# A change to a kernel

A Trainium2 kernel in raw Bass. Each change is traced through the code before it is run; then its result is given, and at the end why.

## The inputs

From the reference program:

~~~python
D_MODEL = 1024
BATCH = 1
SEQ = 512
DEPTH = 2
GRID_W = 64
CTX_LEN = 256
CONV_DIM = 512
CONV_K = 31
ML_HEADS = 4
ML_HEAD_DIM = 128
ML_DIM = ML_HEADS * ML_HEAD_DIM
ML_CHUNK = 128
MLA_HEADS = 8
QK_NOPE = 64
QK_ROPE = 32
V_HEAD = 64
Q_LORA = 768
KV_LORA = 256
ROPE_THETA = 10000.0
ROPE_FREQ = QK_ROPE // 4
MLA_SCALE = (QK_NOPE + QK_ROPE) ** -0.5
Q_BLOCK = 128
D_FF = 4 * D_MODEL
N_BRANCH = 3
LN_EPS = 1e-5
COLS = (2 * CONV_DIM, 3 * ML_DIM, ML_DIM, 4 * ML_HEADS, Q_LORA, KV_LORA, QK_ROPE, N_BRANCH * D_MODEL)
IN_SPLITS = tuple(int(s) for s in np.cumsum(COLS)[:-1])
N_IN = int(sum(COLS))
OFF_GIF = COLS[0] + COLS[1] + COLS[2]
DEPTH_2 = 1
PLE_DIM = 256
D_MIX = D_MODEL
W_GRP = D_MIX // 4
N_HEADS_GRP = 4
HEAD_DIM = W_GRP // N_HEADS_GRP
GMLP_CHUNK = 128
RGLRU_CONV = 4
RGLRU_C = 8.0
HGRN_CHUNK = 64
POOL_WINDOWS = (2, 4, 8, 16)
D_FF_2 = 2816
FFN_CONV = 3
EPS = 1e-6
COLS_A = 2 * W_GRP
COLS_B = 2 * W_GRP
COLS_C = 4 * W_GRP
COLS_D = W_GRP
OFF_B = COLS_A
def setup_inputs(seed=0):
    out = dict(first_inputs(seed))
    for name, value in second_inputs(seed + 1).items():
        if name != "x":
            out[name + "_2"] = value
    return out
def setup_inputs(seed=0):
    import zlib
    import numpy as np
    out = dict(_drawn_inputs(seed))
    spreads = {}
    factors = {'ctx': 6.951,
     'c_ctx': 6.052,
     'b_mod': 5.621,
     'b_dw': 8.0,
     'conv_norm_g': 8.0,
     'conv_norm_b': 8.0,
     'mlstm_norm_g': 8.0,
     'q_norm_g': 8.0,
     'w_uq': 8.0,
     'kv_norm_g': 8.0,
     'w_ukv': 3.712,
     'w_mla_out': 3.668,
     'b_out': 8.0,
     'b1': 8.0,
     'b2': 8.0,
     'norm1_g_2': 3.866,
     'a_ln_g_2': 128.163,
     'a_ln_b_2': 125.559,
     'b_ba_2': 154.335,
     'b_bx_2': 58.915,
     'c_norm_g_2': 86.627,
     'norm2_g_2': 13.272,
     'ffn_conv_b_2': 13.236,
     'norm3_g_2': 200.0,
     'final_g_2': 24.188,
     'a_bs_2': 17.13,
     'b_conv_b_2': 20.849,
     'd_scale_2': 13.355,
     'p_2': 8.0,
     'w_pe_2': 8.0,
     'w_pg_2': 8.0}
    for name, (base, spread) in spreads.items():
        noise = np.random.default_rng([zlib.crc32(name.encode()), seed]).standard_normal(out[name].shape)
        drawn = base * np.exp(spread * noise) if base else spread * noise
        out[name] = jnp.asarray(drawn.astype(out[name].dtype))
    for name, factor in factors.items():
        out[name] = (out[name] * factor).astype(out[name].dtype)
    return out
~~~

## The kernel

This version passes the check below. Parts that the changes do not touch are left out, as marked.

~~~python
from contextlib import ExitStack
import numpy as np
import concourse.bass as bass
from concourse import mybir
F32 = mybir.dt.float32
F32R = mybir.dt.float32r
I32 = mybir.dt.int32
ALU = mybir.AluOpType
ACT = mybir.ActivationFunctionType
AX = mybir.AxisListType
P = 128
D = 1024
KT = D // P
TX, TC = 512, 256
T = TX + TC
NTX, NT = TX // P, T // P
DEPTH = 2
ALPHA = (2 * DEPTH) ** 0.25
# ... lines 19 to 22 left out
MLA_HEADS, NOPE, ROPE, VH = 8, 64, 32, 64
PAIRS = MLA_HEADS // 2
# ... lines 25 to 34 left out
GROUP = P
SLOT = KT * GROUP
# ... lines 37 to 40 left out
LEAD = 2
# ... lines 42 to 45 left out
        self.sem, self.before = sem, 0
    def at(self, k):
        return self.before + k
# ... lines 49 to 51 left out
    def __init__(self, name, first, groups, loads, body, split, split_first, looped, kts=None):
        self.kts = kts or [KT] * body
        self.name, self.first, self.groups, self.loads, self.body = name, first, groups, loads, body
# ... lines 55 to 78 left out
        axis, half, k = d // (2 * f), d // f % 2, d % f
# ... lines 80 to 132 left out
        for name, src, at in tile:
# ... lines 134 to 139 left out
    first = a["w_mod"][0][:, 0:2 * D].reshape(KT, P, 2, KT, P).transpose(3, 1, 0, 2, 4)
# ... lines 141 to 152 left out
def plan_weights(core, a):
    runs, core.runs = [], {}
    def add(name, groups, loads, body=4, split=True, looped=True, kts=None):
        before = runs[-1] if runs else None
# ... lines 157 to 161 left out
        core.runs[name] = run
# ... lines 163 to 220 left out
    core.run_list = runs
    core.n_groups = runs[-1].first + runs[-1].groups
# ... lines 223 to 251 left out
    core.loaded = max(core.loaded, min(upto, core.n_groups))
# ... lines 253 to 266 left out
    at = order.index(q) - LEAD
    if isinstance(i, int) and i == 0 and at < 0:
        split = [r.first + g for r in core.run_list for g in range(r.groups) if r.split[g % r.body]]
        at = split.index(run.first + q) - LEAD
# ... lines 271 to 303 left out
def bodies(eng, n, before=0):
# ... lines 305 to 312 left out
    at = order.index(q) + LEAD
# ... lines 314 to 325 left out
def gemm(core, f, width=T):
    return bank(core, 2 * f, width)
def product(core, pe, run, i, q, use, f, high, low, kts=KT, width=T, first=True, last=True, m=P, ready=None, cuts=None, between=None, late=0, ks=None, done=True):
# ... lines 329 to 340 left out
        for a, b, at in cuts:
# ... lines 342 to 345 left out
        for a, b, at in cuts:
# ... lines 347 to 355 left out
        mm = with_low(k)
    for k in later:
        with_high(k)
        mm = with_low(k)
    if done:
        mm.then_inc((core.weights_used if done is True else done).sem, 1)
def paired_products(core, pe, run, q, use, f, high, low, ready, width=T, cuts=None, between=None):
# ... lines 363 to 368 left out
        for a, b, at in cuts:
# ... lines 370 to 373 left out
        for a, b, at in cuts:
# ... lines 375 to 384 left out
        mm = with_low(0, k)
# ... lines 386 to 391 left out
        if between is not None and k in between:
# ... lines 393 to 395 left out
        mm = with_low(1, k)
# ... lines 397 to 431 left out
        mm = part(0, 0, k, low, last=(k == KT - 1))
# ... lines 433 to 436 left out
        mm = part(1, 1, k, high, last=(k == behind - 1))
# ... lines 438 to 447 left out
def view(core, at, n, width=T):
    return core.arena[:, at:at + n * width].rearrange("p (f t) -> p f t", t=width)
A_QT, A_KT, A_VA, A_SIGO = 0, 3072, 6144, 9240
A_CONV = 12312
ARENA = 16452
R_CQ, R_CKV, R_GIF, RANKS = 0, 6 * T, 8 * T, 9 * T
# ... lines 454 to 468 left out
def col(core, name, k=0, n=1):
    return core.vec[:, core.cols[name] + k:core.cols[name] + k + n]
class FirstModulation:
    def __init__(self, core, a, near):
        self.core, self.source = core, a["first_modulation"]
# ... lines 474 to 476 left out
        self.sums = bank(core, 7, 4 * KT)
# ... lines 478 to 496 left out
    def turn_rows(self, pe, m):
        pe.wait_ge(self.copied.sem, self.copied.at(m + 1))
        pe.wait_ge(self.ready.sem, self.ready.at(m + 1))
        pe.matmul(self.sums[:, 4 * m:4 * m + 4], self.rows[:, m], self.pick, start=True, stop=True).then_inc(self.turned.sem, 1)
# ... lines 501 to 520 left out
    core.tokens_in = [core.flag(f"tokens_loaded{k}") for k in range(KT)]
    core.constants_in, core.vectors_in, cond_in = (core.flag(n + "_loaded") for n in ("constants", "vectors", "conditions"))
    core.cleared, cond_ready = core.flag("rows_cleared"), core.flag("conditions_ready")
    first = core.first = FirstModulation(core, a, near)
# ... lines 525 to 579 left out
        mm = pe.matmul(sums[:, 4 * pair:4 * pair + 4], rows(pair), core.cond_pick, start=True, stop=True)
# ... lines 581 to 587 left out
    for at in (8, 32):
# ... lines 589 to 595 left out
        self.core, self.high, self.low = core, high, low
# ... lines 597 to 629 left out
class Modulated(Features):
# ... lines 631 to 636 left out
    def make_high(self, act, tiles=range(KT), free=None):
        for k in tiles:
            if free is not None:
                free(k)
            for j, a, b in self.spans:
                ins = act.activation(self.high[:, k, a:b], self.core.x[:, k, a:b], ACT.Identity, scale=self.scale(k, j),
                                     bias=self.shift(k, j))
            ins.then_inc(self.high_made.sem, 1)
            if k in self.act_tiles:
                self.wait(act, k - 2)
                for j, a, b in self.spans:
                    ins = act.activation(self.tmp[:, k % 2, a:b], self.core.x[:, k, a:b], ACT.Identity, scale=self.scale(k, j),
                                         bias=self.shift(k, j))
                ins.then_inc(self.made_by_act.sem, 1)
    def make_low(self, dve, tiles=range(KT), free=None):
        for k in range(tiles[0], tiles[-1] + 2):
            if k in tiles and k not in self.act_tiles:
                if k >= 2:
                    self.wait(dve, k - 2)
                for j, a, b in self.spans:
                    ins = dve.tensor_scalar(self.tmp[:, k % 2, a:b], self.core.x[:, k, a:b], self.scale(k, j),
                                            self.shift(k, j), ALU.mult, ALU.add)
                ins.then_inc(self.made.sem, 1)
            if k > tiles[0]:
                self.low_part(dve, k - 1, free)
    def make_low_in_turn(self, dve, k):
        if k >= 2:
            self.wait(dve, k - 2)
        for j, a, b in self.spans:
            ins = dve.tensor_scalar(self.tmp[:, k % 2, a:b], self.core.x[:, k, a:b], self.scale(k, j), self.shift(k, j), ALU.mult,
                                    ALU.add)
        ins.then_inc(self.made.sem, 1)
# ... lines 669 to 694 left out
        mm = pe.matmul(out[:, a:b], core.ones[rows, :], partial[rows, a:b], start=True, stop=True)
# ... lines 696 to 702 left out
        self.rd, self.both = [slice(0, 4), slice(32, 36)], slice(0, 36)
GATES = T + 272
def project_stage(core, l, seam=None):
    nc, both = core.nc, l == 0
# ... lines 707 to 733 left out
        core.u.modulate(l, 0, 1, T, tmp, act_tiles=())
# ... lines 735 to 745 left out
    def _(sp):
        sp.wait_ge(used.sem, core.runs[f"conv{l}"].first + (2 if seam is None else 0))
# ... lines 748 to 822 left out
    def _(act):
# ... lines 824 to 854 left out
        for n, (name, g) in enumerate(order):
# ... lines 856 to 900 left out
            elif (name, g) == ("o", 3):
# ... lines 902 to 905 left out
                for j, (_, _, w, _, _) in enumerate(norms):
                    act.wait_ge(logged.sem, logged.at(j + 1))
                    act.activation(rstd[:, j, 0:w], rstd[:, j, 0:w], ACT.Exp, scale=-0.5).then_inc(rstd_step.sem, 1)
            if n == order.index(("o", 3)) + gates_after:
# ... lines 910 to 912 left out
                act.activation(logsig, logsig, ACT.Exp, scale=-1.0).then_inc(gate_step.sem, 1)
                act.wait_ge(gate_step.sem, gate_step.at(2))
                act.activation(logsig, logsig, ACT.Ln, bias=1.0).then_inc(gate_step.sem, 1)
            if (name, g) == ("qkv", 6):
                for step, k in enumerate((F_, B_, W_)):
                    act.wait_ge(args_ready.sem, args_ready.at(2 * step + 2))
                    act.activation(rows[gates.both, k, :], rows[gates.both, k, :], ACT.Exp).then_inc(row_exp.sem, 1)
                act.wait_ge(args_ready.sem, args_ready.at(8))
                act.activation(gates.mrow[gates.both, 6:12], gates.mrow[gates.both, 6:12], ACT.Exp).then_inc(row_exp.sem, 1)
# ... lines 922 to 929 left out
    def _(dve):
# ... lines 931 to 970 left out
        def gate_rows():
            maximum, mrow, rd, both_rows = gates.maximum, gates.mrow, gates.rd, gates.both
            step = [0]
            def row(ins):
                step[0] += 1
                ins.then_inc(row_step.sem, 1)
# ... lines 977 to 1009 left out
            args = lambda ins: ins.then_inc(args_ready.sem, 2)
# ... lines 1011 to 1070 left out
class SquareSum:
    def __init__(self, core, dve, tmp):
        self.nc, self.dve, self.tmp, self.total, self.step = core.nc, dve, tmp, core.square_sum, core.flag("square_step")
        self.nc.vector.memset(self.total, 0.0).then_inc(self.step.sem, 1)
    def add(self, x, n, before=0):
        self.dve.wait_ge(self.step.sem, self.step.at(2 * n + 1) + 2 * before)
        self.nc.vector.tensor_tensor(self.tmp, x, x, ALU.mult).then_inc(self.step.sem, 1)
        self.dve.wait_ge(self.step.sem, self.step.at(2 * n + 2) + 2 * before)
        self.nc.vector.tensor_tensor(self.total, self.total, self.tmp, ALU.add).then_inc(self.step.sem, 1)
class TokenScale:
    def __init__(self, core, rstd, half, squares, count=D, name="token"):
        self.core, self.rstd, self.half, self.squares, self.count = core, rstd, half, squares, count
        self.summed, self.logged, self.step = (core.flag(f"{name}_{n}") for n in ("summed", "logged", "step"))
    def sum(self, pe):
        total = self.core.flag("square_step")
        pe.wait_ge(total.sem, total.at(0))
        pe.matmul(self.squares, self.core.ones, self.core.square_sum, start=True, stop=True).then_inc(self.summed.sem, 1)
    def first_guess(self, act):
# ... lines 1089 to 1091 left out
        act.activation(self.rstd, self.rstd, ACT.Exp, scale=-0.5).then_inc(self.step.sem, 1)
# ... lines 1093 to 1106 left out
class Turning:
    def __init__(self, core, l):
        self.core, self.kt, self.va, self.gates = core, view(core, A_KT, 4), va_view(core), Gates(core)
# ... lines 1110 to 1120 left out
        copied, at = (self.s["k_copied"], i) if i < self.early else (self.s["v_copied"], 4)
# ... lines 1122 to 1133 left out
    def values(self, pe, h):
# ... lines 1135 to 1144 left out
        both = self.gates.both
# ... lines 1146 to 1152 left out
        both = self.gates.both
        self.core.nc.vector.tensor_copy(self.core.round_ones[both, :], self.core.ones[both, :]).then_inc(self.s["picks_ready"].sem, 1)
    def keep_totals(self, out, recip, recip_ctx):
        p = PAIRS - 1
# ... lines 1157 to 1162 left out
    def divide(self, pool, ctx):
        pool.wait_ge(self.s["inverted"].sem, self.s["inverted"].at(self.parts if ctx else 4))
        result, by = self.quotients[ctx]
        self.core.nc.gpsimd.tensor_tensor(result, result, by, ALU.mult).then_inc(self.s["divided"].sem, 1)
# ... lines 1167 to 1169 left out
def attention_stage(core, l):
    nc, both = core.nc, l == 0
# ... lines 1172 to 1174 left out
    kr_and_one, one_row = core.ranks[NOPE:QH + 1, R_GIF:R_GIF + T], core.ranks[QH:QH + 1, R_GIF:R_GIF + T]
    keys_of = [core.free[:, h * T:(h + 1) * T] for h in range(MLA_HEADS)]
    queries = [core.free[:, at:at + PAIRS * T].rearrange("p (f t) -> p f t", t=T) for at in (F_MLA, 8 * T)]
# ... lines 1178 to 1184 stand in the diff
    first, second = core.parts
    in_first_pair = [[first[:, j, :] for j in range(2)], [second[:, 0, :], core.query_part]]
    round_keys, round_queries = ([in_first_pair[kind] if p == 2 else in_ring[kind] for p in range(PAIRS)] for kind in range(2))
    in_parts = [p > 0 for p in range(PAIRS)]
    low_keys = [[first[:, 2 * p + j, :] for j in range(2)] for p in range(PAIRS)]
    low_queries = [[second[:, (PAIRS, 0)[j] + p, :] for j in range(2)] for p in range(PAIRS)]
# ... lines 1191 to 1194 left out
    recip_ctx = core.rope[:, 2 * TC:3 * TC]
    small_max = core.conv[:, SPARE + TX + P:SPARE + TX + P + 40]
    row_gap, last_totals = 32, bank(core, 6, TC)
# ... lines 1198 to 1200 left out
    s = {n: core.flag("at_" + n) for n in (
        "projected", "kr_step", "kr_rotated", "one_ready", "kr_copied", "raw_copied", "rope_step", "q_rotated", "even_copied", "odd_copied",
        "v_copied", "v_copied_by_act", "rounded", "rough_scored", "max_ready", "rows_turned", "rows_copied", "odd_rows_copied", "scored", "exp_ready",
        "added", "attended", "totaled", "result_copied", "totals_copied", "inverted", "divided", "query_low", "key_low")}
    roughs, scores, result, totals = [gemm(core, n) for n in range(2)], [bank(core, 6 + j, TX) for j in range(2)], bank(core, 4, TX), bank(core, 5, TX)
    ctx_results, rows = [bank(core, 4 if p + 1 < PAIRS else 0, TC) for p in range(PAIRS)], [bank(core, 3, TX), bank(core, 2, TX)]
# ... lines 1207 to 1215 left out
    last_use = {"qr0": ("rope", 0), "qr1": ("rope", 1), f"v{NT - 1}": ("kv", 1)} | {f"qn{p}": ("nope", p) for p in range(PAIRS)}
# ... lines 1217 to 1228 left out
    items = NT + 1 if both else NT
    steps_of = [(p, i) for p in range(PAIRS) for i in range(items)]
    units = [(j, r) for j in range(2) for r in range(NTX)] + ([(j, NTX) for j in range(2)] if both else [])
    units_of = {1: (0, 1), 2: (2, None), 3: (3, 4), 4: (5, None), 5: (6, 7), 6: (8, 9)} if both else {i: (2 * i - 2, 2 * i - 1) for i in range(1, 5)}
    row_sets, closings = (2, 2) if both else (1, 1)
    adds_of_pair = 2 * (items - 1)
    def unit_at(p, i, j):
        return units_of.get(i, (None, None))[j] if p + 1 < PAIRS else None
    def rough_at(p, u):
        return roughs[u % 2 if p else 0]
    def adds_until(p, i, j):
        return p * adds_of_pair + 2 * (max(i, 1) - 1) + j + 1
# ... lines 1241 to 1246 stand in the diff
    max_row = lambda p, j, a, b: (round_queries[p][j] if in_parts[p] else queries[j][:, p, :])[QH:QH + 1, a:b]
    inverse_at = {0: [(0, 0)], 2: [(0, 1)], 4: [(1, 0)]} if both else {1: [(0, 0)], 3: [(0, 1)]}
# ... lines 1249 to 1252 left out
    last_of = lambda p, ctx: p * items + (NT if ctx else NT - 1)
# ... lines 1254 to 1259 left out
    def _(pe):
# ... lines 1261 to 1307 left out
        def unit(p, u):
            j, r = units[u]
            n = p * len(units) + u
            if r in (0, NTX):
                pe.wait_ge(s["rounded"].sem, s["rounded"].at(4 * p + (2 * j + 2 if p else j + 3)))
            if n:
                pe.wait_ge(s["max_ready"].sem, s["max_ready"].at(n - 1 if p and u else n))
            if both and p and u == 1:
                for copied in (s["rows_copied"], s["odd_rows_copied"]):
                    pe.wait_ge(copied.sem, copied.at(row_sets * p))
            rough = rough_at(p, u)
            if r < NTX:
                for a, b in parts(T):
                    mm = pe.matmul(rough[:, a:b], round_queries[p][j][0:QH, r * P:(r + 1) * P], round_keys[p][j][0:QH, a:b],
                                   start=True, stop=True, skip_group_check=True)
            else:
                for c in range(NT - NTX):
                    mm = pe.matmul(rough[:, c * TC:(c + 1) * TC], round_queries[p][j][0:QH, TX + c * P:TX + (c + 1) * P],
                                   round_keys[p][j][0:QH, TX:T], start=True, stop=True, skip_group_check=True)
            mm.then_inc(s["rough_scored"].sem, 1)
        def turn_rows(p, ctx):
            pe.wait_ge(s["max_ready"].sem, s["max_ready"].at((p + 1) * len(units) if ctx else p * len(units) + 2 * NTX))
            for r in range(NTX, NT) if ctx else range(NTX):
                at = (r - NTX if ctx else r) * P
                mm = pe.matmul(rows[ctx][ctx * 64:ctx * 64 + row_gap + 1, at:at + P], small_max[:, r:r + row_gap + 1], core.ident,
                               start=True, stop=True, skip_group_check=True)
            mm.then_inc(s["rows_turned"].sem, 1)
# ... lines 1335 to 1380 left out
        def score(g, j):
            p, i = steps_of[g]
            if g:
                pe.wait_ge(s["exp_ready"].sem, s["exp_ready"].at(2 * g - 1 + j))
# ... lines 1385 to 1395 left out
            if i < NT:
                mm = scored_tile(scores[j], p, j, slice(i * P, (i + 1) * P), slice(0, TX))
            else:
                pe.wait_ge(copied.sem, copied.at(row_sets * p + 2))
                for x in range(NT - NTX):
                    mm = scored_tile(scores[j][:, x * TC:(x + 1) * TC], p, j, slice(TX + x * P, TX + (x + 1) * P), slice(TX, T))
            mm.then_inc(s["scored"].sem, 1)
        def total(p, ctx):
            n = p * closings + ctx
            pe.wait_ge(s["added"].sem, s["added"].at(adds_until(p, NT if ctx else NT - 1, 1)))
            last_ctx = ctx and p + 1 == PAIRS
# ... lines 1407 to 1410 left out
            for j in range(2):
                source, to = (ctx_sums[j], last_totals if last_ctx else totals[:, 0:TC]) if ctx else (sums[j], totals)
                mm = pe.matmul(to[j * VH:(j + 1) * VH, :], core.ones[:, 0:VH], source, start=True, stop=True, skip_group_check=True)
            mm.then_inc(s["totaled"].sem, 1)
        def attend(g):
            p, i = steps_of[g]
            n = p * closings
            pe.wait_ge(s["exp_ready"].sem, s["exp_ready"].at(2 * g + 2))
            if g == 0:
                pe.wait_ge(s["v_copied"].sem, s["v_copied"].at(3))
                pe.wait_ge(s["v_copied_by_act"].sem, s["v_copied_by_act"].at(3))
            if i < NT:
# ... lines 1423 to 1429 stand in the diff
                    pe.wait_ge(s["result_copied"].sem, s["result_copied"].at(n + 1))
                else:
                    pe.wait_ge(turning.s["k_copied"].sem, turning.s["k_copied"].at(turning.early))
# ... lines 1433 to 1439 stand in the diff
            first, second = unit_at(p, i, 0), unit_at(p, i, 1)
# ... lines 1441 to 1456 stand in the diff
            elif both and i == 0 and p:
                total(p - 1, 1)
            if g in mod_steps:
                b = mod_steps.index(g)
                if b:
                    if p + 1 < PAIRS:
# ... lines 1463 to 1469 left out
            if i == 0 and both:
                turn_rows(p, 1)
            if p + 1 == PAIRS and i in turn_at:
                if i == turn_at[0]:
                    for copied in (s["rows_copied"], s["odd_rows_copied"]):
                        pe.wait_ge(copied.sem, copied.at(row_sets * PAIRS))
                turning.keys(pe, i - 1)
# ... lines 1477 to 1483 stand in the diff
    @block.scalar
    def _(act):
        def raw_queries(r):
            projected(act, f"qr{r}")
            act.activation(raw[r][:, 0:wq], spot(f"qr{r}")[:, 0:wq], ACT.Copy, scale=MLA_SCALE).then_inc(s["raw_copied"].sem, 1)
# ... lines 1489 to 1499 stand in the diff
            act.activation(round_queries[p][j][0:QH, 0:wq], queries[j][0:QH, p, 0:wq], ACT.Copy).then_inc(s["rounded"].sem, 1)
        def rounded_keys(p, j):
# ... lines 1502 to 1508 left out
        def row_copy(p, ctx):
            act.wait_ge(s["rows_turned"].sem, s["rows_turned"].at(row_sets * p + ctx + 1))
            n, lo = (TC, TX) if ctx else (TX, 0)
            act.activation(max_row(p, 0, lo, lo + n), rows[ctx][ctx * 64:ctx * 64 + 1, 0:n], ACT.Copy).then_inc(s["rows_copied"].sem, 1)
        def close_attended(p):
            act.wait_ge(s["attended"].sem, s["attended"].at(last_of(p, 0) + 1))
            act.activation(out[:, p, 0:TX], result, ACT.Copy).then_inc(s["result_copied"].sem, 1)
# ... lines 1516 to 1528 left out
        for p in range(PAIRS):
            if p == 1:
                spread_copy(2)
            elif p == 2:
# ... lines 1533 to 1536 left out
                act.activation(mean[:, 0:wz], mean[:, 0:wz], ACT.Exp, scale=-0.5).then_inc(c["step"].sem, 1)
# ... lines 1538 to 1561 left out
        for t in range(1, NT, 2):
# ... lines 1563 to 1565 left out
            act.activation(values[:, t].rearrange("p h e -> p (h e)"), v_bank(t), ACT.Copy).then_inc(s["v_copied_by_act"].sem, 1)
# ... lines 1567 to 1582 left out
        p, kept = PAIRS - 1, turning.s["tail_copied"]
        act.wait_ge(s["attended"].sem, s["attended"].at(last_of(p, 0) + 1))
        act.activation(out[:, p, 0:TX], result, ACT.Copy).then_inc(kept.sem, 1)
# ... lines 1586 to 1588 left out
        if both:
            act.wait_ge(s["attended"].sem, s["attended"].at(last_of(p, 1) + 1))
# ... lines 1591 to 1594 left out
    def _(pool):
# ... lines 1596 to 1602 left out
            if h == 4:
                pool.wait_ge(s["q_rotated"].sem, s["q_rotated"].at(2))
            nc.gpsimd.tensor_copy(keys_of[h][NOPE:QH + 1, :], kr_and_one).then_inc(s["kr_copied"].sem, 1)
# ... lines 1606 to 1622 stand in the diff
            pool.wait_ge(s["inverted"].sem, s["inverted"].at(inverses * p + 2 + ctx))
            nc.gpsimd.tensor_tensor(out[:, p, a:b], out[:, p, a:b], source, ALU.mult).then_inc(s["divided"].sem, 1)
        for g, (p, i) in enumerate(steps_of):
# ... lines 1626 to 1631 left out
    def _(dve):
        def rotate_queries(r):
# ... lines 1634 to 1638 left out
            for i in range(4):
# ... lines 1640 to 1643 left out
                ins = nc.vector.tensor_tensor(dst[:, 0:TX], raw[r][rows, 0:TX], mixed[r][rows, 0:TX], ALU.add)
            ins.then_inc(s["q_rotated"].sem, 1)
# ... lines 1646 to 1660 left out
        def row_copy(p, ctx):
            dve.wait_ge(s["rows_turned"].sem, s["rows_turned"].at(row_sets * p + ctx + 1))
            n, lo = (TC, TX) if ctx else (TX, 0)
            nc.vector.tensor_copy(max_row(p, 1, lo, lo + n), rows[ctx][ctx * 64 + 32:ctx * 64 + 33, 0:n]).then_inc(s["odd_rows_copied"].sem, 1)
# ... lines 1665 to 1672 left out
        def close_attended(p):
            width, lo, source = (TC, TX, ctx_results[p]) if both else (TX, 0, result)
            dve.wait_ge(s["attended"].sem, s["attended"].at(last_of(p, closings - 1) + 1))
# ... lines 1676 to 1720 left out
        for p in range(PAIRS):
# ... lines 1722 to 1727 left out
        for t in range(0, NT, 2):
            projected(dve, f"v{t}")
            nc.vector.tensor_copy(values[:, t].rearrange("p h e -> p (h e)"), v_bank(t)).then_inc(s["v_copied"].sem, 1)
            for u in range(t + 5, min(t + 7, len(units))):
                maximum(0, u)
        row_copy(0, 0)
        for g, (p, i) in enumerate(steps_of):
            if i == items - 1 and p + 1 < PAIRS:
                row_copy(p + 1, 0)
            first, second = unit_at(p, i, 0), unit_at(p, i, 1)
            if first is not None:
                maximum(p + 1, first)
            if i == 1 and p and not both:
                close_totals(p - 1)
            if second is not None:
                maximum(p + 1, second)
            if i == 0 and p:
                close_attended(p - 1)
# ... lines 1746 to 1749 left out
            if i == 0 and both:
                row_copy(p, 1)
            for ctx, which in (inverse_at if p + 1 < PAIRS else inverse_at_last).get(i, []) if p else []:
                invert(p - 1, ctx, which)
            for kind, j in lows_at.get(i, []) if p + 1 < PAIRS and in_parts[p + 1] else []:
                (query_low if kind == "query" else key_low)(p + 1, j)
            if p + 1 == PAIRS:
# ... lines 1757 to 1760 left out
        dve.wait_ge(s["scored"].sem, s["scored"].at(2 * len(steps_of)))
# ... lines 1762 to 1784 left out
def mlstm_stage(core, l, hidden):
    nc, both = core.nc, l == 0
# ... lines 1787 to 1795 left out
    at = R_CQ
# ... lines 1797 to 1807 left out
    at = R_GIF - 2 * 532
# ... lines 1809 to 1872 left out
    def _(pe):
# ... lines 1874 to 1899 left out
        for n, (d, c, out) in enumerate(steps):
# ... lines 1901 to 1918 left out
            if out:
# ... lines 1920 to 1925 left out
                mm.then_inc(s["attended"].sem, 1)
    @block.scalar
    def _(act):
        def decays(n):
# ... lines 1930 to 1932 left out
            if k >= 2:
                act.wait_ge(s["attended"].sem, s["attended"].at(k - 1))
# ... lines 1935 to 1954 left out
    def _(pool):
# ... lines 1956 to 1970 left out
        def divide(n):
# ... lines 1972 to 1974 left out
            values, recip = num[k % 2][:, :, 0:P], den[k % 2][:, 8:12].unsqueeze(2).to_broadcast([P, 4, P])
            if fresh[n]:
                nc.gpsimd.tensor_tensor(hs[:, c], values, recip, ALU.mult).then_inc(added.sem, 1)
            else:
                nc.gpsimd.tensor_tensor(values, values, recip, ALU.mult).then_inc(added.sem, 1)
                pool.wait_ge(added.sem, added.at(pool_steps[n] - 1))
                nc.gpsimd.tensor_tensor(hs[:, c], hs[:, c], values, ALU.add).then_inc(added.sem, 1)
# ... lines 1982 to 1996 left out
    def _(dve):
        def probs(n):
# ... lines 1999 to 2010 left out
        def numerator(n):
            k = out_no[n]
            dve.wait_ge(s["attended"].sem, s["attended"].at(k + 1))
# ... lines 2014 to 2045 left out
    core.head_norm = HeadNorm(core, l, s, hs, mean_var, shift, sigo, mla, mla_out, ntk, len(outs), n_steps, pool_steps[outs[-1]],
                              heads_of_act, lambda dve: moments(dve, stat_late), lambda dve: denominator(dve, n_steps - 1), divide_late)
class LateModulation:
    def __init__(self, core, l, a, heads_out):
        self.core, self.l, self.n = core, l, 2 if l == 0 else 1
# ... lines 2051 to 2092 left out
        first, last = self.until[b, i, f]
# ... lines 2094 to 2114 left out
class HeadNorm:
    def __init__(self, core, l, s, hs, mean_var, shift, sigo, mla, mla_out, ntk, n_outs, n_steps, n_added, of_act, late_moments,
                 last_denominator, divide_late):
        self.core, self.l, self.s, self.hs, self.mean_var, self.shift, self.sigo = core, l, s, hs, mean_var, shift, sigo
# ... lines 2119 to 2130 left out
    def free_high(self, act, k):
        s = self.s
        if k == 4:
            act.wait_ge(s["attended"].sem, s["attended"].at(self.n_outs))
# ... lines 2135 to 2206 left out
    nc, both = core.nc, l == 0
# ... lines 2208 to 2362 left out
def scale_residual(core, act, l, g, bias, spans, after=None):
    ready = core.flag("gated_bias_ready")
    act.wait_ge(ready.sem, ready.at(1))
    for k in range(KT):
        if after is not None:
            after(k)
        for j, (a, b) in enumerate(spans):
            ins = act.activation(core.x[:, k, a:b], core.x[:, k, a:b], ACT.Identity, scale=ALPHA, bias=core.gated_bias[:, k, j:j + 1])
            if j == len(spans) - 1:
                ins.then_inc(core.flag("residual_scaled").sem, 1)
# ... lines 2373 to 2376 left out
def add_total(core, dve, k, w, x_ready, before=0):
# ... lines 2378 to 2380 left out
    if k:
        dve.wait_ge(step.sem, step.at(before + k))
        core.nc.vector.tensor_tensor(core.total[:, 0:w], core.total[:, 0:w], x, ALU.add).then_inc(step.sem, 1)
    else:
        core.nc.vector.tensor_copy(core.total[:, 0:w], x).then_inc(step.sem, 1)
class Seam:
    def __init__(self, core, l, following, ranges, tiles, cols, gains, spans, first_gain, first_bias):
        self.core, self.nc, self.l, self.following, self.ranges = core, core.nc, l, following, ranges
        self.y, self.square_total, self.total = tiles[0:2], tiles[2], tiles[3]
# ... lines 2390 to 2411 left out
        at = 5 * 512 + TC if j == 2 else 7 * 512 + 8 * j
# ... lines 2413 to 2475 left out
    def add_tile(self, dve, k, a, b, late):
        v, x = self.nc.vector, self.core.x
        total, squares, y = self.total[:, a:b], self.square_total[:, a:b], self.y[k % 2][:, a:b]
# ... lines 2479 to 2481 left out
            v.tensor_tensor(total, total if k > 1 else x[:, 0, a:b], x[:, k, a:b], ALU.add).then_inc(self.s["total"].sem, 1)
# ... lines 2483 to 2502 left out
        at = 1 + 8 * h
# ... lines 2504 to 2611 left out
    def finish(self, act, k):
        for h, (a, b) in enumerate(self.ranges):
# ... lines 2614 to 2616 left out
            ins = act.activation(x, x, ACT.Identity, scale=col(self.core, f"ln2_g{self.l}", k), bias=col(self.core, f"ln2_b{self.l}", k))
# ... lines 2618 to 2628 left out
        self.core, self.nc = core, core.nc
# ... lines 2630 to 2644 left out
        act.activation(self.e, self.z, ACT.Exp, scale=-1.0).then_inc(self.exped.sem, 1)
# ... lines 2646 to 2666 left out
class TokenSquares:
    def __init__(self, core, seam, rstd, cols):
        self.core, self.nc, self.seam, self.rstd = core, core.nc, seam, rstd
        self.mean, self.half, self.first, self.exact = (cols[:, 4 * n:4 * n + 4] for n in range(4))
        self.sums, self.wide = seam.col_sum(2, 0, NTX), bank(core, 7, TX)
# ... lines 2672 to 2682 left out
    def add(self, dve):
        total = self.seam.square_total
# ... lines 2685 to 2697 left out
        act.activation(self.first, self.mean, ACT.Sqrt, bias=self.core.eps[:, 1:2]).then_inc(self.s["root"].sem, 1)
# ... lines 2699 to 2726 left out
def out_mlp_stage(core, l, seam):
    nc, both = core.nc, l == 0
# ... lines 2729 to 2742 left out
    total, square_total, shift, mean, rstd, half = core.total, *(tile(n) for n in range(9, 14))
# ... lines 2744 to 2748 left out
    if both:
        cuts = [(0, 512, 0), (512, T + 4, 512)]
        pieces = [(a, b, lambda t, a=a, b=b: t[:, a:b]) for a, b in spans]
        result = [lambda f, a=a, b=b: gemm(core, f)[:, a:b] for a, b in spans]
    else:
# ... lines 2754 to 2756 left out
        result = [lambda f: bank(core, 2 * f, 1024).rearrange("p (g e) -> p g e", e=512)[:, :, 0:256]]
    extra = lambda f: bank(core, 2 * f, 1024)[:, T:T + 2 * ns]
    if not both:
        core.gate_rates = GateRates(core)
# ... lines 2761 to 2773 left out
    def _(pe):
# ... lines 2775 to 2783 left out
        def sums():
# ... lines 2785 to 2831 left out
    def _(act):
# ... lines 2833 to 2840 left out
        for k in range(KT):
# ... lines 2842 to 2849 left out
            for j, (a, b) in enumerate(spans):
                ins = act.activation(u.high[:, k, a:b], core.x[:, k, a:b], ACT.Copy, scale=gain[:, k, j:j + 1])
# ... lines 2852 to 2872 left out
        def residual(q):
            act.wait_ge(s["normalised"].sem, s["normalised"].at(q + 1))
            for j, (a, b) in enumerate(spans):
                ins = act.activation(core.x[:, q, a:b], core.x[:, q, a:b], ACT.Identity, scale=res_gain[:, q:q + 1],
                                     bias=res_bias[:, q, j:j + 1])
            ins.then_inc(scaled.sem, 1)
        for i, last in bodies(act, quarters, 1):
            for q in range(KT):
# ... lines 2881 to 2884 left out
                for j, (a, b, _) in enumerate(pieces):
                    ins = act.activation(tmp[:, a:b], pre_of[own(i, q)][:, a:b], ACT.Relu,
# ... lines 2887 to 2910 left out
    def _(dve):
# ... lines 2912 to 2939 left out
        def add_branch(q, gates, ready, n=ns):
            ready()
            for j, (a, b) in enumerate(spans[0:n]):
                x = core.x[:, q, a:b]
                ins = nc.vector.scalar_tensor_tensor(x, gemm(core, q % 2)[:, a:b], mod[:, gates + q, j:j + 1], x, ALU.mult, ALU.add)
            ins.then_inc(free[q % 2].sem, 1)
        for k in range(KT):
# ... lines 2947 to 2954 left out
            for j, (a, b) in enumerate(spans):
                ins = nc.vector.scalar_tensor_tensor(u.low[:, k, a:b], core.x[:, k, a:b], gain[:, k, j:j + 1],
# ... lines 2957 to 2984 left out
        def evict(i, q):
# ... lines 2986 to 2992 left out
            for j, (a, b, piece) in enumerate(pieces):
                ins = nc.vector.scalar_tensor_tensor(piece(to), piece(mean), cols[:, j:j + 1], result[j](q % 2), ALU.mult, ALU.add)
# ... lines 2995 to 3077 left out
    core.mix = s_view(core, S_MIX, 8)
    levels = core.arena[:, S_CONST:S_CONST + 8 * P].bitcast(I32)
    core.levels = levels.rearrange("p (l t) -> p l t", t=P)
    core.pool_inv = s_view(core, S_CONST + 8 * P, 2)
    at = [S_SCRATCH]
# ... lines 3083 to 3086 left out
    core.xb = take(2 * (TX + XB_PAD)).rearrange("p (f t) -> p f t", f=2)
    core.xd = take(2 * (TX + POOL_PAD)).rearrange("p (f t) -> p f t", f=2)
    core.diag = take(6 * P).rearrange("p (m e) -> p m e", e=P)
    core.ws = take(4 * P).rearrange("p (h s) -> p h s", s=P)
    core.bs = take(4 * P)[0:1, :]
    core.take = take
def mixer_stage(core, a, seam):
# ... lines 3094 to 3122 left out
    sums = [take(2 * width).rearrange("p (f t) -> p f t", t=width) for _ in range(2)]
# ... lines 3124 to 3158 left out
    at = {}
# ... lines 3160 to 3359 left out
    def _(sp):
# ... lines 3361 to 3367 left out
        sp.dma_start(core.arena[:, S_CONST:S_CONST + N_SECOND], a["second"]).then_inc(loaded.sem, 16)
# ... lines 3369 to 3525 left out
    def _(act):
        def exps(lev):
            act.wait_ge(args.sem, args.at(lev + 1))
            for half in range(2):
                x = level(facs[lev % 2], lev, half)
                act.activation(x, x, ACT.Exp, scale=-1.0 if half == 0 else 1.0).then_inc(expd.sem, 1)
# ... lines 3532 to 3542 left out
        for i in range(run.groups):
# ... lines 3544 to 3557 left out
            if i == 4:
                act.wait_ge(step.sem, step.at(at["to chunk end"]))
                act.activation(dl, chunked(bb)[:, :, CHUNK - 1].rearrange("p (f n) -> p f n", f=2), ACT.Exp).then_inc(exped.sem, 1)
                act.activation(flat(facs[1]), flat(facs[1]), ACT.Exp).then_inc(exped.sem, 1)
                exps(0)
            if i == 5:
                act.wait_ge(step.sem, step.at(at["short conv 1"]))
                act.activation(flat(qe), flat(bb), ACT.Exp).then_inc(exped.sem, 1)
# ... lines 3566 to 3568 left out
            if i == 6:
# ... lines 3570 to 3577 left out
                for f in range(2):
                    act.activation(r[:, f], r[:, f], ACT.Exp, scale=neg[:, f:f + 1]).then_inc(rates.sem, 1)
# ... lines 3580 to 3834 left out
def ple_stage(core, a, out):
# ... lines 3836 to 3860 left out
    def _(sp):
# ... lines 3862 to 3866 left out
        sp.wait_ge(stored.sem, stored.at(16 * NTX))
# ... lines 3868 to 3980 left out
    core.square_sum = core.space(core.all, "square_sum", TX)
    core.p_input = a["p_columns"].rearrange("(f p) t -> p f t", p=P)
# ... lines 3983 to 3993 left out
        core.u = core.u3
# ... lines 3995 to 4004 left out
def build(nc, a, out, cols):
    core = Core()
    core.nc = nc
    with ExitStack() as ctx:
        def sb(name, shape):
            return ctx.enter_context(nc.sbuf_tensor(name, shape, F32))
# ... lines 4011 to 4018 left out
        core.flag, core.retire = signal, retire
        core.weights_landed = [ctx.enter_context(nc.semaphore(f"weights_landed{s}")) for s in range(SLOTS)]
        core.weights_used, core.high_ready, core.split_ready = signal("weights_used"), signal("high_parts_ready"), signal("weights_split")
        core.tile_free = [signal(f"product_tile{f}_free") for f in range(4)]
        core.ps = ctx.enter_context(nc.psum_tensor("ps", [P, 8 * 512], F32))[:, :]
# ... lines 4024 to 4029 stand in the diff
            return stack.enter_context(nc.sbuf_tensor(name, [P, n], F32, side=side))[:, :]
        def features(stack, name, n, width, kind=Features, side="left"):
# ... lines 4032 to 4054 left out
        with ExitStack() as layers:
# ... lines 4056 to 4062 left out
            near = nc.alloc_sbuf_tensor_at("first_modulation", [P, 4, KT, 2, P], F32,
                                           offset=nc.sbuf_base + (4 * (ARENA - A_CONV) + 31) // 32 * 32)[:, :, :, :, :]
            setup_stage(core, a, near)
            seam = None
            for l in range(DEPTH):
                w, late = (T, TX) if l == 0 else (TX, TX)
                with ExitStack() as branches:
                    core.conv = space(branches, f"conv{l}", ARENA - A_CONV)
                    with ExitStack() as outer:
                        core.ranks = space(outer, f"ranks{l}", RANKS)
                        core.query_part = nc.alloc_sbuf_tensor_at(f"query_part{l}", [P, T], F32R,
                                                                  offset=nc.sbuf_base - 4 * RANKS + 4 * (NT * 512 + 6 * TX))[:, :]
# ... lines 4075 to 4119 left out
def kernel(**inputs):
# ... lines 4121 to 4126 left out
    base, rope, second = constants()
# ... lines 4128 to 4136 left out
~~~

## The check

Each version is built for the chip and then run in the instruction-level simulator with its race detector on. The run must end, and the outputs must be finite and agree with the reference within bounds. A version can fail by a data race, a semaphore race, a deadlock, NaN or inf, wrong values, a read of memory that it has not written, or a refusal by the build. The simulator fills memory that was never written with NaN and refuses most reads of bytes that still belong to an earlier tile.

## Change 1, to the kernel above

~~~diff
--- before.py
+++ after.py
@@ -1178,7 +1178,11 @@
     out = queries[0]
     values = core.ranks[:, 0:NT * MLA_HEADS * VH].rearrange("p (n h e) -> p n h e", n=NT, e=VH)
     at = NT * MLA_HEADS * VH
-    probs = [core.ranks[:, at + n * TX:at + (n + 1) * TX] for n in range(4)]
+    halved = lambda ap: ap.rearrange("p (x t) -> p x t", t=TC)
+    probs = [halved(core.ranks[:, at + n * TX:at + (n + 1) * TX]) for n in range(4)]
+    probs += [tile[:, :, T:SLOT] for tile in core.ring_ends]
+    probs_of = lambda g, j: probs[(2 * g + j) % len(probs)]
+    deep = len(probs) // 2
     sums = [core.ranks[:, at + (4 + j) * TX:at + (5 + j) * TX] for j in range(2)]
     ctx_sums = [core.rope[:, j * TC:(j + 1) * TC] for j in range(2)]
     in_ring = [[tile[:, j, 0:T] for j in range(2)] for tile in (core.ring_high, core.ring_low)]
@@ -1241,6 +1245,8 @@
     mod_steps = [g for g, (p, i) in enumerate(steps_of) if both and i in (2, 4)]
     n_steps = len(mod_steps)
     assert 2 * n_steps == n_mods
+    values_behind = lambda g: [] if g == 0 else {0: [g - 1] if both else [g - 2, g - 1], 2: [g - 2, g - 1], 4: [g - 2, g - 1],
+                                                 6: [g - 2, g - 1]}.get(steps_of[g][1], [])
     halves = [(0, TC), (TC, TX)]
     lows_at = {1: [("query", 0)], 3: [("key", 0)], 4: [("query", 1)], 5: [("key", 1)]} if both else \
         {2: [("query", 0), ("key", 0)], 4: [("query", 1), ("key", 1)]}
@@ -1423,7 +1429,7 @@
                 if i == 0 and p:
                     pe.wait_ge(s["result_copied"].sem, s["result_copied"].at(n))
                 for j in range(2):
-                    mm = pe.matmul(result[j * VH:(j + 1) * VH, :], values[:, i, 2 * p + j, :], probs[(2 * g + j) % 4],
+                    mm = pe.matmul(result[j * VH:(j + 1) * VH, :], values[:, i, 2 * p + j, :], probs_of(g, j),
                                    start=(i == 0), stop=(i == NT - 1), skip_group_check=True)
             else:
                 if p + 1 < PAIRS:
@@ -1433,7 +1439,7 @@
                 for x in range(NT - NTX):
                     for j in range(2):
                         mm = pe.matmul(ctx_results[p][j * VH:(j + 1) * VH, :], values[:, NTX + x, 2 * p + j, :],
-                                       probs[(2 * g + j) % 4][:, x * TC:(x + 1) * TC], start=(x == 0), stop=(x == NT - NTX - 1),
+                                       probs_of(g, j)[:, x, :], start=(x == 0), stop=(x == NT - NTX - 1),
                                        skip_group_check=True)
             mm.then_inc(s["attended"].sem, 1)
         for g, (p, i) in enumerate(steps_of):
@@ -1441,16 +1447,20 @@
             score(g, 0)
             if p and i == 1 and not both:
                 total(p - 1, 0)
-            if i == items - 1 and p + 1 < PAIRS:
+            if i == items - 1 and p + 1 < PAIRS and not both:
                 turn_rows(p + 1, 0)
             if first is not None:
                 if g == 1:
                     pe.wait_ge(s["v_copied_by_act"].sem, s["v_copied_by_act"].at(3))
                 unit(p + 1, first)
+            for of in values_behind(g):
+                attend(of)
+            if i == items - 1 and p + 1 < PAIRS and both:
+                turn_rows(p + 1, 0)
+            if i % 2 == 0 and second is not None:
+                unit(p + 1, second)
             score(g, 1)
-            if g:
-                attend(g - 1)
-            if second is not None:
+            if i % 2 and second is not None:
                 unit(p + 1, second)
             if both and i == NT:
                 total(p, 0)
@@ -1477,7 +1487,8 @@
                 turning.values(pe, i - 1)
         for n in range(turning.early, NT):
             turning.keys(pe, n)
-        attend(len(steps_of) - 1)
+        for of in [len(steps_of) - 1] if both else range(len(steps_of) - 2, len(steps_of)):
+            attend(of)
         total(PAIRS - 1, closings - 1)
         if both:
             turn_mods(n_steps - 1).then_inc(mod_turned.sem, 1)
@@ -1489,11 +1500,11 @@
         def exponent(g, j):
             p, i = steps_of[g]
             act.wait_ge(s["scored"].sem, s["scored"].at(2 * g + j + 1))
-            if g >= 2:
-                act.wait_ge(s["attended"].sem, s["attended"].at(g - 1))
-                before, at = steps_of[g - 2]
+            if g >= deep:
+                act.wait_ge(s["attended"].sem, s["attended"].at(g - deep + 1))
+                before, at = steps_of[g - deep]
                 act.wait_ge(s["added"].sem, s["added"].at(adds_until(before, at, j)))
-            act.activation(probs[(2 * g + j) % 4], scores[j], ACT.Exp).then_inc(s["exp_ready"].sem, 1)
+            act.activation(probs_of(g, j), halved(scores[j]), ACT.Exp).then_inc(s["exp_ready"].sem, 1)
         def rounded_queries(p, j):
             if p == 2 and in_parts[p]:
                 act.wait_ge(s["kr_copied"].sem, s["kr_copied"].at(MLA_HEADS))
@@ -1606,17 +1617,17 @@
         pool.wait_ge(s["kr_copied"].sem, s["kr_copied"].at(MLA_HEADS))
         def add(g, j):
             p, i = steps_of[g]
-            here = probs[(2 * g + j) % 4]
+            here, total = probs_of(g, j), halved(sums[j])
             pool.wait_ge(s["exp_ready"].sem, s["exp_ready"].at(2 * g + j + 1))
             if i == NT:
-                ins = nc.gpsimd.tensor_tensor(ctx_sums[j], here[:, 0:TC], here[:, TC:2 * TC], ALU.add)
+                ins = nc.gpsimd.tensor_tensor(ctx_sums[j], here[:, 0, :], here[:, 1, :], ALU.add)
             elif i == 1:
                 if p and j == 0:
                     pool.wait_ge(s["totaled"].sem, s["totaled"].at(closings * p))
-                ins = nc.gpsimd.tensor_tensor(sums[j], probs[(2 * g - 2 + j) % 4], here, ALU.add)
+                ins = nc.gpsimd.tensor_tensor(total, probs_of(g - 1, j), here, ALU.add)
             else:
                 pool.wait_ge(s["added"].sem, s["added"].at(adds_until(p, i - 1, j)))
-                ins = nc.gpsimd.tensor_tensor(sums[j], sums[j], here, ALU.add)
+                ins = nc.gpsimd.tensor_tensor(total, total, here, ALU.add)
             ins.then_inc(s["added"].sem, 1)
         def divide(p, ctx):
             source, a, b = ((recip, 0, TX), (recip_ctx, TX, T))[ctx]
@@ -4024,6 +4035,8 @@
         core.ring = sb("weight_ring", [P, SLOTS, SLOT])
         core.ring_high, core.ring_low = (ctx.enter_context(nc.sbuf_tensor(f"weights_{part}", [P, LEAD, SLOT], F32R))
                                          for part in ("high", "low"))
+        core.ring_ends = [nc.alloc_sbuf_tensor_at(f"ring_ends{n}", [P, LEAD, SLOT], F32, offset=nc.sbuf_base - 4 * (2 - n) * LEAD * SLOT)[:, :, :]
+                          for n in range(2)]
         x = sb("x_features", [P, KT * T])
         core.x = x[:, :].rearrange("p (f t) -> p f t", t=T)
         def space(stack, name, n, side="left"):
~~~

### Trace

1. The hunks in order.
- Hunk 1: `probs` becomes six [P,2,256] views, four in `core.ranks` and two at columns 768:1024 of both slots of `ring_high` and `ring_low`. `deep` is 3.
- Hunk 2: `values_behind` says which steps' `attend` runs at step g.
- Hunks 3 and 4: the value matmuls read `probs_of(g, j)`.
- Hunk 5: `attend` moves before `score(g, 1)`. `turn_rows(p+1, 0)` moves after it when `both`. The second unit of an even i moves before `score(g, 1)`.
- Hunk 6: the tail attends one step (`both`) or two.
- Hunk 7: `exponent` waits on step g-3.
- Hunk 8: Pool's adds use three-dimensional views.
- Hunk 9: `ring_ends` are F32 aliases of the two ring tiles.

2. Do the aliases land on the ring? Each tile holds 2*1024*4 = 8192 bytes per partition. The generator allocates high, then low, and the aliases follow at once. n=0 gives base-16384 (high), n=1 gives base-8192 (low). `T:SLOT` is 768:1024, 256 columns in each of two slots, so 512 values, the size of one TX tile. `in_ring` uses `0:T`, so the round keys and queries are disjoint. The addresses are right.

3. Are the operands legal? `halved` gives [P,2,256] with a unit inner step; dim 0 stays the partition. ACT reads PSUM `halved(scores[j])`, one 2 KiB bank, and writes SBUF. Pool touches only SBUF, with equal shapes on all three operands. The matmul's moving operand is 128 x 2 x 256 = 512 columns, within the Trainium skill's TensorE limit, into 512 columns of bank 4. Both sides hold the same count in the same order. Context slices `[:, x, :]` are 256 columns, as `x * TC:(x + 1) * TC` was.

4. Is each step attended once and in order? `both`, items 7: g=2 takes 0,1; g=4 takes 2,3; g=6 takes 4,5; g=7 (i=0) takes 6; g=9 takes 7,8; and so on to g=27 (i=6), which takes 25,26; the tail takes 27. Second layer, items 6: g=2: 0,1; g=4: 2,3; g=6 (i=0): 4,5; g=22: 20,21; tail 22,23. Every step appears once and ascending, so `attended` still counts g+1.

5. Are the probs slots reused safely? `exponent(3, j)` writes the slot of step 0. It waits `attended.at(1)`, the end of `attend(0)`, and `adds_until(0, 0, j)` = j+1, the add at i=1 that reads step 0's probs. A middle trip: `exponent(10, j)` reuses step 7 (p=1, i=0), waits `attended` 8 and `added` 12+j+1, the i=1 add of pair 1. `exponent(9, j)` reuses step 6 (i=6): `attended` 7, `added` 10+j+1, the context add. Both readers are covered.

6. Can the delayed attends deadlock with the exponents? At g=4, `attend(3)` needs `exp_ready` 8; `exponent(3, *)` needs `attend(0)`, issued at g=2. At g=6, `attend(5)` needs exponent 5, which needs `attend(2)` from g=4. At g=9, `attend(8)` needs exponent 8, which needs `attend(5)` from g=6. At g=27, `attend(26)` needs exponent 26, needing `attend(23)`, done at g=25 (i=4). Second layer: g=8's `attend(7)` needs `attend(4)`, from g=6; the tail's `attend(23)` needs `attend(20)`, from g=22. Before any attend at g, both scores of g-1 are issued. This cycle does not exist.

7. Does Pool block it? The add at i=1 with p>0 waits `totaled.at(closings * p)`. For p=1 with `both`, `total(0, 1)` runs at g=7, waiting `added` 12, the add of step 6. Exponent 10 wants the add of step 8 after that. In the second layer `total(0, 0)` runs at g=7 after `score(7, 0)` and needs the add of step 5, whose exponent needs `attend(2)` and the add of step 2. No loop closes here.

8. `attend(6)` at g=7 waits `result_copied.at(1)`, and now stands before `score(7, 1)` rather than after it. ACT's `close_attended(0)` waits `attended` 6, met at g=6. If ACT runs it before `exponent(7, 1)`, this proceeds; only a place after that exponent would hang. The ACT step loop is left out, so the printed lines show no hang.
DVE's `close_attended(0)` at i=0 waits `attended` 7, which PE reaches through the same attend.
`attend(7)`, at g=9, waits `result_copied.at(2)`, two steps after the copies become possible.

9. Do the moved `turn_rows` and units clash? At i=6 with `both`, PE issues unit 8 (bank 0), attends, turns rows into bank 3, then unit 9, two 256-column matmuls at roughs[1][0:512], bank 2. `turn_rows` waits `max_ready` 8 of the pair, so unit 7's banks 2 and 3 have been read. Unit 8 waits on 7 maxima, available from DVE's step i=5. DVE's order is `row_copy`, maximum 8, maximum 9; `row_copy` needs `turn_rows`, which needs neither of those maxima. DVE's bank 3 copy does not meet unit 9's bank 2. In the second layer at i=2, unit 3 needs maxima 0 and 1 from DVE's step i=1, whose `close_totals` needs the total issued at i=1. All closes.

10. A removed block: at g=1 `attend(0)` used to carry the `v_copied` wait ahead of `unit(1, 1)`, which writes banks 2 and 3. `attend(0)` now comes at g=2 with its own wait, so the values themselves are safe. For the bank: with `both`, `unit(1, 1)` waits `max_ready` 10 and `odd_rows_copied` 2; DVE's `row_copy(0, 0)` stands behind the whole v loop, and the Trainium skill gives VectorE a strict FIFO. In the second layer `max_ready` 8 alone is reached before the copy of t=4. The wait for the odd row before `score(0, 1)` lies in left-out lines, though that row is operand data of that score. Neither `v_bank` nor that wait is printed, so no conflict can be read off.

11. Who else writes the ring ends? Before: the last projections' weights are read by PE ahead of the scores, and the first ring exponent, step 2, waits `scored` 5, later on PE. TensorE matmuls complete in order. During: the round tiles stay in 0:768. After: the final ring step is 26 with `both`, attended before `score(27, 1)`; in the second layer it is 23, attended after the last score. DVE's unchanged `scored.at(2 * len(steps_of))` wait is followed by left-out lines. If these split new weights into the ring, they would race with step 23; no printed line says that they do.

12. Weighing: slot reuse, attend order, shapes, addresses and the moved units all hold by count. The riskiest new access is the exponent's write to the ring ends; its reuse is closed by `attended.at(g - deep + 1)` with the matching `added` wait. What remains is the tail of the second layer (a race) and ACT's place for `close_attended` (a hang), both in unseen lines. The forecast is a pass, with the tail race as the chief doubt.

Verdict before the run: it passes the check (chance of passing: 64 in 100).

### Result

The version passed the check. It also gave the right result on a Trainium2 chip.

## Why change 1 passed

A near version failed with a data race:

~~~text
RaceCondition: Single-core race (core 0)
WRITE(conv0) without proper synchronization with prior op READ(conv0) which is PE instruction #2007, but this WRITE is only synchronized with PE instructions through #2002.
Prior Instruction I-3372 :  PE Matmult wait:S[at_max_ready_84]>=18 out=[dt.float32@ps_set+1536:[[4096, 33], [1, 128]]] in=[dt.float32@constants_set:[[900, 128], [1, 128]], dt.float32@conv0_set+3952:[[4140, 128], [1, 33]]] start_tensor_calc=True stop_tensor_calc=True tile_size=(128, 64) tile_position=(0, 0) 
[cut]
~~~

From that version to this one:

~~~diff
--- before.py
+++ after.py
@@ -1744,11 +1744,9 @@
         row_copy(0, 0)
         for g, (p, i) in enumerate(steps_of):
+            if i == items - 1 and p + 1 < PAIRS:
+                row_copy(p + 1, 0)
             first, second = unit_at(p, i, 0), unit_at(p, i, 1)
-            if i == items - 1 and p + 1 < PAIRS and not both:
-                row_copy(p + 1, 0)
             if first is not None:
                 maximum(p + 1, first)
-            if i == items - 1 and p + 1 < PAIRS and both:
-                row_copy(p + 1, 0)
             if i == 1 and p and not both:
                 close_totals(p - 1)
~~~

The easiest place to break is the reuse of `small_max`. Change 1 moves `turn_rows(p + 1, 0)`, when `both`, behind `unit(p + 1, first)` and the two attends. Previously unit 8's completion came after the turn on PE, and the Trainium skill says matmuls complete in program order, so the scores of unit 8 implied that the turn had read `small_max`. Now they do not.

What keeps it right is DVE's order at i = 6: `row_copy(p + 1, 0)` stands before `maximum(p + 1, first)`. Its wait on `rows_turned`, raised by the turn's last matmul, puts the maximum's write behind the turn's read.

The near version put `row_copy` after that maximum when `both`, and the race detector (a rule met in the message) refused a `conv0` write. The message pins the read: `at_max_ready` >= 18 is 10 + 8, so `turn_rows(1, 0)`; `ps_set+1536` is bank 3; 33 columns are `row_gap + 1`. The write was ordered only through PE #2002, likely unit 8's last matmul. `attend(4)` and `attend(5)` make four matmuls, so #2007 fits the turn's first. The write is likely maximum 8; its body is left out.

This version also gave the right result on a chip. The near version was not run there.

The trace in hindsight. The outcome was right, but the deciding risk was not traced. Step 9 set out the right order, "`row_copy`, maximum 8, maximum 9", and used it only against a deadlock and a bank clash; `small_max`, which the moved `turn_rows` reads and the maxima likely write, was not tested. Step 12 named the write to the ring ends as the riskiest access; the near run points to the `small_max` order instead.

Steps 4 to 7 recount correctly: attends, `attended` and `added` values. Steps 8, 10 and 11 rested on left-out lines: ACT's place for `close_attended`, the wait before the first score, and what follows the second layer's tail. The passing run settles those three doubts for the simulator's check.

To carry over. When a reader such as `turn_rows` moves behind work whose completion another engine waits on, check which wait now orders that engine's next write to the buffer read, here `rows_turned` in `row_copy` ahead of `maximum`.
